# A change to a kernel

A Trainium2 kernel in Tile. Each change is traced through the code before it is run; then its result is given, and at the end why.

## The inputs

From the reference program:

~~~python
D_MODEL = 1024
BATCH = 1
SEQ = 512
DEPTH = 1
DEC_BATCH = 8
DEC_SEQ = 4
PAST_LEN = 4096
PAGE_SIZE = 128
BRANCH_W = D_MODEL // 2
N_BRANCH = 3
LRU_W = BRANCH_W
LRU_BLOCKS = 8
LRU_BW = LRU_W // LRU_BLOCKS
CONV_W = 4
LRU_C = 8.0
HG_HEADS = 4
HG_DK = BRANCH_W // HG_HEADS
HG_DV = BRANCH_W // HG_HEADS
HG_CHUNK = 64
HG_F_MIN = 1e-20
RW_HD = 64
RW_HEADS = BRANCH_W // RW_HD
RW_LORA_W = 64
RW_LORA_A = 64
RW_LORA_G = 128
RW_GN_EPS = 64e-5
RW_COLS = 3 * BRANCH_W + RW_LORA_W + RW_LORA_A + RW_LORA_G
D_FF = ((8 * D_MODEL // 3 + 255) // 256) * 256
PLE_DIM = 256
EPS = 1e-6
IN_SPLIT = (LRU_W, LRU_W, HG_HEADS * HG_DK, HG_HEADS * HG_DK, HG_HEADS * HG_DV, HG_HEADS * HG_DV, RW_COLS, N_BRANCH * D_MODEL)
IN_COLS = sum(IN_SPLIT)
kernel_name = 'hybrid_rglru_hgrn2_rwkv7_step'
~~~

The reference program's inputs, by name, type and shape:

~~~text
x_prompt: float32 [1, 512, 1024]
x_sample: float32 [8, 4, 1024]
p_prompt: float32 [1, 1, 512, 256]
p_sample: float32 [1, 8, 4, 256]
state_conv_a: float32 [1, 8, 3, 512]
state_lru_a: float32 [1, 8, 512]
state_hgrn: float32 [1, 8, 4, 128, 128]
state_rwkv: float32 [1, 8, 8, 64, 64]
state_shift_c: float32 [1, 8, 1792]
norm_pre_mix: float32 [1, 1024]
w_in: float32 [1, 1024, 7936]
conv_w: float32 [1, 4, 512]
conv_b: float32 [1, 512]
lru_wa: float32 [1, 8, 64, 64]
lru_ba: float32 [1, 512]
lru_wx: float32 [1, 8, 64, 64]
lru_bx: float32 [1, 512]
lru_lambda: float32 [1, 512]
hg_lower_bounds: float32 [1, 512]
hg_norm_g: float32 [1, 512]
rw_mu: float32 [1, 1792]
rw_w0: float32 [1, 512]
rw_w_up: float32 [1, 64, 512]
rw_a0: float32 [1, 512]
rw_a_up: float32 [1, 64, 512]
rw_g_up: float32 [1, 128, 512]
rw_k_k: float32 [1, 512]
rw_k_a: float32 [1, 512]
rw_r_k: float32 [1, 8, 64]
rw_ln_g: float32 [1, 512]
rw_ln_b: float32 [1, 512]
w_branch: float32 [1, 3, 512, 1024]
w_out: float32 [1, 1024, 1024]
norm_post_mix: float32 [1, 1024]
norm_pre_ffn: float32 [1, 1024]
w_ffn_gate: float32 [1, 1024, 2816]
w_ffn_up: float32 [1, 1024, 2816]
w_ffn_down: float32 [1, 2816, 1024]
norm_post_ffn: float32 [1, 1024]
w_ple: float32 [1, 256, 1024]
w_ple_gate: float32 [1, 1024, 1024]
norm_ple: float32 [1, 1024]
~~~

## The kernel

This version passes the check below. Parts that the changes do not touch are left out, as marked.

~~~python
from contextlib import ExitStack
import concourse.bass as bass
import concourse.tile as tile
from concourse import mybir
from concourse._compat import with_exitstack
from concourse.masks import make_identity
F32 = mybir.dt.float32
F32R = mybir.dt.float32r
U8 = mybir.dt.uint8
AF = mybir.ActivationFunctionType
ALU = mybir.AluOpType
PSUM = bass.MemoryType.PSUM
P = 128
SEQ = 512
NB = 8
NS = 4
ND = NB * NS
T = SEQ + ND
DM = 1024
KD = DM // P
DFF = 2816
PLE = 256
CW = 4
RWT = 14
KN = dict(W=300, C0=1000, C1=1000, C2=1000, C3=1000, C4=1000, C5=1000, C6=1000, C7=1000, AH0=10, NRAW=6, GF=0, CD=1, SE0='VV', SE1='GG', SE2='VV', SE3='VV', HE='G', HO='V', NH=3, NK=8, NG=6, ND_=8, NE0='V', NE1='G', RE='V', DS='G', DV='G', AX=1, LV=1, GM0=0, CST='G', FG1=2, FG2=2, OLD=1, DGM='G', FKE='G', JF=3, JM=1, JFF=3, HP=0, RAWB=3, WHB=3, WKB=2, ADDE='G', KKE='G', SWE='G', HD='G')
NRAW, W_AHEAD = KN['NRAW'], KN['W']
AH0 = KN['AH0']
PA, PB_, PC_ = 0, 0, 1
GRAM_FIRST = (0,) if KN['GF'] else ()
S_MIX, S_END = 272, 272
J_IN = False
J_FFN = KN['JF'] & 1, KN['JF'] >> 1
J_MIX, J_FF, J_END = (KN['JM'] & 1, KN['JM'] >> 1), (KN['JFF'] & 1, KN['JFF'] >> 1), (1, 0)
GRP = 1
PLE_ENG = 0
EPS = 1e-6
GN_EPS = 64e-5
DECAY = 0.6065306597126334
SLOT = 1152
FG = ((0, 6), (6, 6), (12, 6), (18, 4))
PADW = 3 + SEQ + NB * (CW - 1 + NS)
VEC_COLS = {}
def _vec_layout():
    off = 0
    for name, n in (
        ("npm", 8), ("cb", 4), ("cw", 16), ("ba", 4), ("bx", 4), ("lam", 4), ("hlb", 4), ("hng", 4),
        ("mu", 14), ("w0", 4), ("a0", 4), ("kk", 4), ("ka", 4), ("rk", 4), ("lng", 4), ("lnb", 4),
        ("npost", 8), ("npffn", 8), ("npoffn", 8), ("nple", 8),
    ):
        VEC_COLS[name] = off
        off += n
    return off
NVEC = _vec_layout()
# ... lines 54 to 60 left out
):
    nc = tc.nc
    V, S, G, PE = nc.vector, nc.scalar, nc.gpsimd, nc.tensor
    cnt = [0]
    EN = {'V': V, 'G': G}
    RAW_ENG = EN[KN['RE']]
    def nm(s):
        cnt[0] += 1
        return f"{s}_{cnt[0]}"
    const = ctx.enter_context(tc.tile_pool(name="const", bufs=1))
    arena = ctx.enter_context(tc.tile_pool(name="arena", bufs=1))
    wraw = ctx.enter_context(tc.tile_pool(name="wraw", bufs=KN["RAWB"]))
    dram = ctx.enter_context(tc.tile_pool(name="dram", bufs=1, space=bass.MemoryType.DRAM))
    whl = ctx.enter_context(tc.tile_pool(name="whl", bufs=KN["WHB"]))
    work = ctx.enter_context(tc.tile_pool(name="work", bufs=KN["WKB"]))
    psA = ctx.enter_context(tc.tile_pool(name="psA", bufs=2, space=PSUM))
    psB = ctx.enter_context(tc.tile_pool(name="psB", bufs=4, space=PSUM))
    NSLOT = 28
    free = list(range(NSLOT))
    where = {}
    def alloc(shape, old=bool(KN['OLD'])):
        assert free, "no slot is free"
        i = free.pop(0 if old else -1)
        t = arena.tile([P, SLOT], F32, tag=f"slot{i}", name=nm("ar"))
        where[id(t)] = (i, t)
        w = 1
        for d in shape[1:]:
            w *= d
        assert w <= SLOT, shape
        return t
    def drop(*ts):
        for t in ts:
            free.append(where.pop(id(t))[0])
    def pb():
        return psB.tile([P, 512], F32, tag="pb", name=nm("pb"))
    def pin(ins, on=True):
        if on:
            tc.keep_in_program_order(ins)
    def mm(out, lhsT, rhs, start=True, stop=True, skip=False):
        if skip:
            PE.matmul(out, lhsT=lhsT, rhs=rhs, start=start, stop=stop, skip_group_check=True)
        else:
            PE.matmul(out, lhsT=lhsT, rhs=rhs, start=start, stop=stop)
    def half(ap):
        return ap.rearrange("p (h n) -> p h n", h=2)
    CB = 24
    raw0 = wraw.tile([P, KD, P], F32, tag="raw", name=nm("raw"))
    vec = const.tile([P, NVEC], F32, name="vec")
# ... lines 109 to 111 left out
    def vcol(name, j=0, n=1):
        o = VEC_COLS[name] + j
        return vec[:, o:o + n]
    class Rows:
        def __init__(self, n, dtype=F32, old=True):
            self.s = [alloc([P, 2, T], old) for _ in range(n // 2)]
            self.dt = dtype
        def pair(self, g):
            t = self.s[g][:, 0:2 * T]
            return t if self.dt == F32 else t.bitcast(self.dt)
        def __call__(self, k, sl=slice(0, T)):
            return self.pair(k // 2)[:, T * (k % 2):T * (k % 2) + T][:, sl]
        def drop(self):
            drop(*self.s)
    def load_x(between=None):
        x = Rows(KD)
        for k in range(KD):
            nc.sync.dma_start(x(k), x_in[:, k, :])
            if k == 0 and between:
                between()
        return x
    with tc.high_priority():
        x_sb = load_x(lambda: nc.sync.dma_start(raw0[:, KD // 2:, :], w_in[CB + 12][:, KD // 2:, :]))
    ident = const.tile([P, P], F32, name="ident")
    make_identity(nc, ident)
    ones = const.tile([P, P], F32, name="ones")
    G.memset(ones, 1.0)
    bones = const.tile([P, P], F32, name="bones")
# ... lines 140 to 142 left out
    eps_t = const.tile([P, 1], F32, name="eps_t")
    G.memset(eps_t, EPS)
    tiny = const.tile([P, 1], F32, name="tiny")
    gneps_t = const.tile([P, 1], F32, name="gneps_t")
    G.memset(gneps_t, GN_EPS)
    l2_t = const.tile([P, 1], F32, name="l2_t")
    G.memset(l2_t, 6.931471805599453)
    def sel(ap, pattern, base, cm, op=ALU.is_ge):
        G.affine_select(out=ap, in_=ap, compare_op=op, fill=0.0, base=base, pattern=pattern, channel_multiplier=cm)
    LEVELS = (2, 4, 8, 16, 32, 64, 128)
    NMASK = 5
    rs = const.tile([P, T], F32, name="rs")
# ... lines 155 to 160 left out
    shst = const.tile([P, RWT, NB], F32, name="shst")
    G.dma_start(shst, shift_in)
    nsh = const.tile([P, RWT, NB + 1], F32, name="nsh")
    nconv = const.tile([P, 4, NB + 1, CW - 1], F32, name="nconv")
    nlru = const.tile([P, 4, NB + 1], F32, name="nlru")
    lmask = const.tile([P, NMASK, P], U8, name="lmask")
    gmask = const.tile([P, 2, 2, 64], F32, name="gmask")
    smask64 = const.tile([P, 64], F32, name="smask64")
    dmask = const.tile([64, 2, ND], F32, name="dmask")
    smask = const.tile([64, NB], F32, name="smask")
    cst = const.tile([P, 4, NB, CW - 1], F32, name="cst")
    h0 = const.tile([P, 4, NB], F32, name="h0")
    sm = const.tile([P, 8, 4], F32, name="sm")
    sp4 = const.tile([P, 4], F32, name="sp4")
    nsp8 = const.tile([P, 4], F32, name="nsp8")
    lb = const.tile([P, 4], F32, name="lb")
    lb1 = const.tile([P, 4], F32, name="lb1")
    hng4 = const.tile([P, 4], F32, name="hng4")
    def more_constants():
# ... lines 180 to 214 left out
        DE = G if KN['CST'] == 'G' else nc.sync
# ... lines 216 to 242 left out
    ka1 = const.tile([P, 4], F32, name="ka1")
    V.tensor_scalar(ka1, vcol("ka", 0, 4), -1.0, 1.0, op0=ALU.mult, op1=ALU.add)
    KH = 4
    split_eng = [EN[c] for c in KN['SE0']]
    def split_w(hi, lo, raw, eng=V):
        S.activation(hi, raw, AF.Copy)
        eng.tensor_tensor(lo, raw, hi.bitcast(F32), ALU.subtract)
    def load_w(ap, K):
        raw = wraw.tile([P, KD, P], F32, tag="raw", name=nm("raw"))
        nc.sync.dma_start(raw[:, 0:K, :], ap)
        return raw
    ahead = [W_AHEAD]
    def weights(ap, K, raw=None):
        parts = []
        with tc.high_priority(ahead[0]):
            raw = load_w(ap, K) if raw is None else raw
            for k0 in range(0, K, KH):
                n = min(KH, K - k0)
                hi = whl.tile([P, KH, P], F32R, tag="hi", name=nm("hi"))
                lo = whl.tile([P, KH, P], F32R, tag="lo", name=nm("lo"))
                split_w(hi[:, 0:n, :], lo[:, 0:n, :], raw[:, k0:k0 + n, :], split_eng[k0 // KH])
                parts.append((hi, lo))
        return lambda k: [t[:, k % KH, :] for t in parts[k // KH]]
    def held_weights(ap, K, eng):
        slots = [alloc([P, K, P], True) for _ in range(1 if K <= 4 else 2)]
        with tc.high_priority(W_AHEAD):
            raw = load_w(ap, K)
            hl = []
            for i in range(2):
                t = slots[i] if K > 4 else slots[0][:, 512 * i:512 * i + 512]
                hl.append(t[:, 0:P * K].bitcast(F32R).rearrange("p (k n) -> p k n", k=K))
            for k0 in range(0, K, KH):
                n = min(KH, K - k0)
                split_w(hl[0][:, k0:k0 + n, :], hl[1][:, k0:k0 + n, :], raw[:, k0:k0 + n, :], eng)
        return (lambda k: [t[:, k, :] for t in hl]), slots
    def products(K, w, acts, outs, ks=None):
        a_hi, a_lo = acts
        for k in range(K) if ks is None else ks:
            hi, lo = w(k)
            for i, (wt_, a) in enumerate(((hi, a_hi), (hi, a_lo), (lo, a_hi))):
                for ps, sl in outs:
                    mm(ps, wt_, a(k, sl), start=(k == 0 and i == 0), stop=(k == K - 1 and i == 2))
    def proj(ap, K, acts, split=(272, 272), raw=None):
        ps = psA.tile([P, 2, 512], F32, tag="pa", name=nm("pa"))
        products(K, weights(ap, K, raw), acts, [(ps[:, 0, 0:split[0]], slice(0, split[0])),
                                           (ps[:, 1, 0:split[1]], slice(split[0], T))])
        return ps
    HS, HM, HE = ((slice(0, n), slice(n, T)) for n in (272, S_MIX, S_END))
    def wid(sl):
        return sl.stop - sl.start
    def by_halves(units, hs, acts, nkeep, evac, between, eng=V, group=1):
# ... lines 294 to 314 left out
    def split_to(hi, lo, src):
        S.activation(hi, src, AF.Copy)
        V.tensor_tensor(lo, src, hi.bitcast(F32), ALU.subtract)
    big = ctx.enter_context(tc.tile_pool(name="big", bufs=1))
    act_h = big.tile([P, KD, T], F32R, name="act_h")
    act_l = big.tile([P, KD, T], F32R, name="act_l")
    act = (lambda k, sl=slice(0, T): act_h[:, k, sl], lambda k, sl=slice(0, T): act_l[:, k, sl])
    class Rstd:
        def __init__(self, sl, join=False):
            self.join = join
            w = self.w = wid(sl)
            n = min(4, SLOT // w)
            self.t = alloc([P, n, w])
            self.acc, self.q0, self.q1, self.r = (self.t[:, w * (i % n):w * (i % n) + w] for i in range(4))
            self.n = 0
        def add(self, src, eng=V):
            k = self.n
            self.n += 1
            q = (self.q0, self.q1)[k % 2]
            if k == 0:
                S.activation(self.acc, src, AF.Square)
            elif k == KD - 1 and not self.join:
                V.tensor_tensor(q, src, src, ALU.mult)
            else:
                S.activation(q, src, AF.Square)
                if k < KD - 1 or self.join:
                    eng.tensor_tensor(self.acc, self.acc, q, ALU.add)
        def get(self, r=None, ps=None, preload=False):
            r = self.r if r is None else r
            self.n = 0
            if preload:
                pin(S.activation(tiny, eps_t, AF.Sqrt))
            ps = psA.tile([P, 2, 512], F32, tag="pa", name=nm("pn"))[:, 0] if ps is None else ps
            mm(ps[:, 0:self.w], ones, self.acc, stop=bool(self.join))
            if not self.join:
                mm(ps[:, 0:self.w], ones, (self.q0, self.q1)[(KD - 1) % 2], start=False)
            S.activation(r, ps[:, 0:self.w], AF.Sqrt, bias=eps_t, scale=1.0 / DM)
            V.reciprocal(r, r)
            return r
        def drop(self):
            drop(self.t)
    raw_act = (Rows(KD, F32R), Rows(KD, F32R))
    for k in range(KD):
        S.activation(raw_act[0](k), x_sb(k), AF.Copy, scale=vcol("npm", k))
# ... lines 359 to 369 left out
    def first_norm():
        for h in range(2):
            ps = pb()
            mm(ps[:, 0:272], ones, acc1[:, HS[h]], stop=bool(J_IN))
            if not J_IN:
                mm(ps[:, 0:272], ones, sq1[(KD - 1) % 2][:, HS[h]], start=False)
            S.activation(r1[:, HS[h]], ps[:, 0:272], AF.Sqrt, bias=eps_t, scale=1.0 / DM)
            V.reciprocal(r1[:, HS[h]], r1[:, HS[h]])
        drop(*n1)
    def normalise():
        for k in range(KD):
            t = work.tile([P, T], F32, tag="ht", name=nm("ht"))
            V.scalar_tensor_tensor(t, x_sb(k), vcol("npm", k), r1, op0=ALU.mult, op1=ALU.mult)
            split_to(act[0](k), act[1](k), t)
        for t in (x_sb, *raw_act):
            t.drop()
    def w_in_proj(ct, split=(272, 272), acts=act, raw=None):
        return proj(w_in[ct], KD, acts, split, raw)
    XA, GA, BQ, BF, BI, BG, GT = 0, 4, 8, 12, 16, 20, 38
    def split_y(y):
        hi, lo = alloc([P, 2, T]), alloc([P, 2, T])
        split_to(flat(hi).bitcast(F32R), flat(lo).bitcast(F32R), flat(y))
        drop(y)
        return hi, lo
    TW = (256, 288)
    TS = (slice(0, 256), slice(256, T))
    def j2(t):
        return t[:, 0:2 * T].rearrange("p (j n) -> p j n", j=2)
    def flat(t):
        return t[:, 0:2 * T]
    cd_slots = [alloc([P, 553 + 552]) for _ in range(KN['CD'])]
    ncd = [0]
    par = [slice(0, 64), slice(64, 128)]
# ... lines 403 to 428 left out
        def __init__(self, hf):
            self.hf, self.w = hf, TW[hf]
            self.r, self.k, self.v = (alloc([P, 4, self.w], True) for _ in range(3))
        def f4(self, t):
            return t[:, 0:4 * self.w]
        def l4(self, t):
            return self.f4(t).rearrange("p (l n) -> p l n", l=4)
    def ar5(t):
        return t[:, 0:1024].rearrange("p (l q x n) -> p l q x n", l=2, q=2, x=4)
    def kb_cols(s, e):
        o = 64 * s if e == 0 else 128 + 64 * (1 - s)
        return slice(o, o + 64)
    def kb4(t):
        return t[:, 0:1024].rearrange("p (l q x) -> p l q x", l=2, q=2)
    def rw_prep(z):
# ... lines 444 to 477 left out
        for y in z:
            y.AR = [alloc([P, 8, P], True) for _ in range(2)]
            y.PC = work.tile([P, 4, 12], F32, tag="pc", name=nm("pc"))
            def pview(t, m, e):
                q = y.l4(t)[:, 2 * m:2 * m + 2, 0:256].rearrange("p l (q e n) -> p l q e n", e=2, n=64)
                return q[:, :, :, e, :] if e < 2 else q
            def to_ar(s, x, u):
                for m in range(2):
                    if s:
                        V.tensor_tensor(ar5(y.AR[m])[:, :, :, 2:4, :], pview(x, m, 2), pview(u, m, 2), ALU.mult)
                        continue
                    for e in range(2):
                        V.tensor_tensor(ar5(y.AR[m])[:, :, :, 1 - e, :], pview(x, m, e), pview(u, m, e), ALU.mult)
                if y.hf:
                    V.tensor_tensor(ard[:, :, s, :], y.l4(x)[:, :, 256:288], y.l4(u)[:, :, 256:288], ALU.mult)
            def to_kb(s, x, u):
                for m in range(2):
                    for e in range(2):
                        V.tensor_tensor(kb4(y.KB[m])[:, :, :, kb_cols(s, e)], pview(x, m, e), pview(u, m, e), ALU.mult)
                if y.hf:
                    V.tensor_tensor(kbd[:, :, s, :], y.l4(x)[:, :, 256:288], y.l4(u)[:, :, 256:288], ALU.mult)
# ... lines 499 to 547 left out
    def gm(y, c, h):
        o = 512 * (h % 2) + P * (h // 2)
        return y.Gm[c][:, o:o + P].rearrange("p (s n) -> p s n", s=2)
    def rw_inverse(z):
        M = [None if hf in GRAM_FIRST else alloc([P, 16, 64]) for hf in range(2)]
# ... lines 553 to 569 left out
        for hf in range(2):
            for r in range(4):
                rows, cols = slice(32 * r, 32 * r + 32), slice(32 * (r % 2), 32 * (r % 2) + 32)
                if hf in GRAM_FIRST:
                    for q in range(2):
                        g = z[hf].Gm[2 * q + 1 - r // 2][:, 0:1024].rearrange("p (hp l s n) -> p hp l s n", hp=2, l=4, s=2)
                        S.activation(Md[rows, 16 * hf:16 * hf + 16, :].rearrange("p (hp q l) n -> p hp q l n", hp=2, q=2)
                                     [:, :, q], g[rows, :, :, 0, cols], AF.Copy)
                    continue
                mv = M[hf][:, 0:1024].rearrange("p (m n) -> p m n", n=64)
                S.activation(Md[rows, 16 * hf:16 * hf + 16, :], mv[rows, :, cols], AF.Copy)
        def corner(hf, e, r0, m):
            if hf in GRAM_FIRST:
                o = 512 * (m // 8) + 128 * (m % 4) + 32
                return z[hf].Gm[2 * (m % 8 // 4) + e][r0, o:o + 32]
            return M[hf][r0, 64 * m + 32:64 * m + 64]
# ... lines 586 to 591 left out
        for j in range(31):
            n, w = 31 - j, j + 1
            V.tensor_tensor(Tmp[:, j + 1:32, 0:w], Lm[:, j + 1:32, j:j + 1].to_broadcast([P, n, w]),
                            Tv[:, j:j + 1, 0:w].to_broadcast([P, n, w]), ALU.mult)
            V.tensor_tensor(Tv[:, j + 1:32, 0:w], Tv[:, j + 1:32, 0:w], Tmp[:, j + 1:32, 0:w], ALU.add)
        V.transpose(Tm[:, 0:1024].rearrange("p (i m) -> p i m", m=32), Tv)
        V.transpose(Lt[:, 0:1024].rearrange("p (j m) -> p j m", m=32), Tv.rearrange("p i j -> p j i"))
        TT = [Mt, alloc([P, 16, 64])]
# ... lines 600 to 607 left out
        for r in range(4):
            rows = slice(32 * r, 32 * r + 32)
            if r % 2 == 0:
                S.activation(Tn[rows], tn[rows], AF.Copy)
            for hf in range(2):
                S.activation(z[hf].TTv[rows, :, 32 * (r % 2):32 * (r % 2) + 32], tb[rows, 16 * hf:16 * hf + 16], AF.Copy)
        for hf in range(2):
            TTv = z[hf].TTv
            for e in range(2):
                r0 = slice((1 - e) * 64, (1 - e) * 64 + 32)
                r1_ = slice((1 - e) * 64 + 32, (1 - e) * 64 + 64)
                ps = pb()
                for m in range(16):
# ... lines 621 to 627 left out
    def unit(c, h):
        return 8 * (h % 2) + 4 * (c // 2) + h // 2
    def rw_bytoken(y):
        y.VU = [alloc([P, 16, 64], True) for _ in range(2)]
        v4 = y.l4(y.v)
        for q in range(2):
            ps = pb()
            for l in range(4):
                PE.transpose(ps[:, P * l:P * l + P], v4[:, l, P * q:P * q + P], ident)
            for e in range(2):
                S.activation(y.VU[q][par[e], 512 * e:512 * e + 512], ps[par[e], :], AF.Copy)
        if not y.hf:
            drop(y.v)
        for m in range(2):
            kv = y.KB[m][:, 0:1024].rearrange("p (l c n) -> p l c n", l=2, c=4)
            G.tensor_tensor(kv, kv, y.PC[:, 2 * m:2 * m + 2, 0:4].unsqueeze(3).to_broadcast([P, 2, 4, P]), ALU.mult)
        for m in range(2):
            for l in range(2):
                ps = pb()
                for c in range(4):
                    PE.transpose(ps[:, P * c:P * c + P], y.KB[m][:, 512 * l + P * c:512 * l + P * c + P], ident)
                S.activation(y.KB[m][:, 512 * l:512 * l + 512], ps, AF.Copy)
        y.at = alloc([P, 2, 512], True)
        for q in range(2):
            ps = pb()
            for l in range(4):
                PE.transpose(ps[:, P * l:P * l + P], y.AR[l // 2][:, 512 * (l % 2) + 256 * q:512 * (l % 2) + 256 * q + P],
                             ident)
            S.activation(y.at[:, 512 * q:512 * q + 512], ps, AF.Copy)
    def rw_solve(y):
        for e in range(2):
            br = par[1 - e]
            ps = pb()
            for q in range(2):
                for h in range(8):
                    hp, l = h % 2, h // 2
                    mm(ps[par[hp], 128 * l + 64 * q:128 * l + 64 * q + 64],
                       y.at[br, 512 * q + P * l + 64 * hp:512 * q + P * l + 64 * hp + 64], y.TTv[br, unit(q * 2, h), :])
            for m in range(2):
                S.activation(ar5(y.AR[m])[:, :, :, 1 - e, :],
# ... lines 668 to 670 left out
        for q in range(2):
            vu = [y.VU[q][:, 512 * e:512 * e + 512].rearrange("p (h n) -> p h n", h=8) for e in range(2)]
            ps = pb()
            for e in range(2):
                for h in range(8):
                    mm(ps[par[1 - e], 64 * h:64 * h + 64], gm(y, 2 * q + e, h)[par[e], 0, :], vu[e][par[e], h, :])
            V.tensor_copy(xs, ps)
            ps = pb()
            for e in range(2):
                br = par[1 - e]
                for h in range(8):
                    mm(ps[br, 64 * h:64 * h + 64], y.TTv[br, unit(2 * q, h), :], xs[br, 64 * h:64 * h + 64])
            for e in range(2):
                br = par[1 - e]
                S.activation(vu[e][br], ps[br].rearrange("p (h n) -> p h n", h=8), AF.Copy, scale=-1.0)
        drop(y.TT)
    def rw_seq(z, y, SB, ST):
        y.O = alloc([P, 4, y.w], True)
        O4 = y.l4(y.O)
        for c in range(4):
            first = y.hf == 0 and c == 0
            last = y.hf == 1 and c == 3
            br = par[1 - c % 2]
            q, e, kb = c // 2, c % 2, P * c
            so, sn = SB[c % 2], SB[(c + 1) % 2]
            vu = y.VU[q][:, 512 * e:512 * e + 512].rearrange("p (h n) -> p h n", h=8)
            def ar(l, s):
                return ar5(y.AR[l // 2])[:, l % 2, c // 2, 2 + c % 2 if s else 1 - c % 2, :]
            if not first:
                ps = pb()
                for l in range(4):
                    if not PA:
                        mm(ps[br, P * l:P * l + P], ar(l, 0), so[:, l, :])
                        continue
                    for hp in range(2):
                        o = slice(64 * hp, 64 * hp + 64)
                        mm(ps[br, P * l + 64 * hp:P * l + 64 * hp + 64], ar(l, 0)[par[hp]], so[par[hp], l, o])
                V.tensor_tensor(vu[br], ps[br].rearrange("p (h n) -> p h n", h=8), vu[br], ALU.add)
            ps = pb()
            for h in range(8):
                hp, l = h % 2, h // 2
                o = kb + 512 * (l % 2) + 64 * hp
                mm(ps[par[hp], 64 * l:64 * l + 64], y.KB[l // 2][:, o:o + 64], vu[:, h, :])
            pv = ps[:, 0:256].rearrange("p (l n) -> p l n", l=4)
            S1 = work.tile([P, 4, 64], F32, tag="st", name=nm("st"))
            for hp in range(2):
                o = sn[par[hp], :, 64 * hp:64 * hp + 64]
                if first:
                    V.tensor_copy(o, pv[par[hp]])
                else:
                    V.tensor_tensor(o, pv[par[hp]], ST[par[hp]], ALU.add)
            if first:
                V.tensor_copy(S1, pv)
            else:
                V.tensor_tensor(S1, pv, ST, ALU.add)
            if last:
                G.dma_start(rwp_out, S1)
            else:
                ST = work.tile([P, 4, 64], F32, tag="sd", name=nm("sd"))
                pc = y.PC[:, :, c + 1:c + 2] if c < 3 else z[1].PC[:, :, 0:1]
                G.tensor_tensor(ST, S1, pc.to_broadcast([P, 4, 64]), ALU.mult)
            pso = pb()
            for l in range(4):
                if not first and not PB_:
                    mm(pso[:, 64 * l:64 * l + 64], so[:, l, :], ar(l, 1), start=True, stop=False, skip=True)
                for hp in range(2):
                    h = 2 * l + hp
                    if not first and PB_:
                        mm(pso[par[hp], 64 * l:64 * l + 64], so[par[hp], l, 64 * hp:64 * hp + 64], ar(l, 1)[par[hp]],
                           start=True, stop=False, skip=True)
                    mm(pso[par[hp], 64 * l:64 * l + 64], vu[:, h, :], gm(y, c, h)[:, 1, :], start=first, stop=True, skip=True)
            S.activation(O4[:, :, 64 * c:64 * c + 64], pso[:, 0:256].rearrange("p (l n) -> p l n", l=4), AF.Copy)
            drop(y.Gm[c])
        drop(*y.KB, *y.VU, *y.AR)
        return ST
    def rw_decode(y):
        v4, O4 = y.l4(y.v), y.l4(y.O)
        for m in range(2):
            b1, S0, vm = (alloc([P, SLOT]) for _ in range(3))
            VUd = b1[0:64, 0:256].rearrange("p (h n) -> p h n", h=4)
            KBtd = b1[0:64, 256:512].rearrange("p (l n) -> p l n", l=2)
            Gd = b1[0:64, 512:768].rearrange("p (h s n) -> p h s n", h=4, s=2)
            xi = b1[:, 768:1024]
            xo = b1[:, 1024:1152].rearrange("p (l s n) -> p l s n", l=2, s=2)
            uc = vm[:, 0:256]
            S0v = S0[:, 0:1024].rearrange("p (l b n) -> p l b n", l=2, b=NB)
            G.dma_start(S0v, rw_s0[:, 2 * m:2 * m + 2])
            ls = (2 * m, 2 * m + 1)
            ps = pb()
            for i, l in enumerate(ls):
                PE.transpose(ps[0:32, P * i:P * i + P], v4[:, l, 256:288], ident)
            S.activation(b1[0:32, 0:256], ps[0:32, 0:256], AF.Copy)
            ps = pb()
            for i, l in enumerate(ls):
                PE.transpose(ps[0:64, P * i:P * i + P], kbd[:, l].rearrange("p s n -> p (s n)"), ident)
            S.activation(b1[0:64, 256:512], ps[0:64, 0:256], AF.Copy)
            for hp in range(2):
                ps = pb()
                for i, l in enumerate(ls):
                    mm(ps[0:64, 64 * i:64 * i + 64], kbd[par[hp], l].rearrange("p s n -> p (s n)"),
                       ard[par[hp], l].rearrange("p s n -> p (s n)"))
                V.tensor_tensor(Gd[:, hp:4:2], ps[0:64, 0:128].rearrange("p (h s n) -> p h s n", h=2, s=2),
                                dmask.unsqueeze(1).to_broadcast([64, 2, 2, ND]), ALU.mult)
            ps = pb()
            pv = ps[:, 0:128].rearrange("p (l s n) -> p l s n", l=2, s=2)
            for h in range(4):
                hp, i = h % 2, h // 2
                for b in range(NB):
                    mm(pv[par[hp], i, :, NS * b:NS * b + NS], S0v[par[hp], i, b, :],
                       ard[par[hp], ls[i], :, NS * b:NS * b + NS])
            S.activation(xo, pv, AF.Copy)
            ps = pb()
            for i in range(2):
                PE.transpose(ps[0:32, P * i:P * i + P], xo[:, i, 0, :], ident)
            S.activation(xi[32:64, :], ps[0:32, 0:256], AF.Copy)
            ps = pb()
# ... lines 787 to 798 left out
            for h in range(4):
                hp, i = h % 2, h // 2
                mm(ps[par[hp], ND * i:ND * i + ND], VUd[:, h, :], Gd[:, h, 1, :])
            V.tensor_tensor(O4[:, 2 * m:2 * m + 2, 256:288], ps[:, 0:2 * ND].rearrange("p (l n) -> p l n", l=2),
                            xo[:, :, 1, :], ALU.add)
            for i, l in enumerate(ls):
                for hp in range(2):
                    EN[KN['DGM']].tensor_tensor(vm[0:64, 512 * hp:512 * hp + 512].rearrange("p (b n) -> p b n", b=NB),
                                    VUd[:, 2 * i + hp, :].unsqueeze(1).to_broadcast([64, NB, 64]),
                                    smask.unsqueeze(2).to_broadcast([64, NB, 64]), ALU.mult)
                ps = pb()
                for hp in range(2):
                    mm(ps[par[hp], :], KBtd[:, i, 64 * hp:64 * hp + 64], vm[0:64, 512 * hp:512 * hp + 512])
                sv = S0v[:, i]
                V.tensor_tensor(sv, ps.rearrange("p (b n) -> p b n", b=NB), sv, ALU.add)
                V.tensor_tensor(sv, sv, y.PC[:, l, 4:12].unsqueeze(2).to_broadcast([P, NB, 64]), ALU.mult)
                G.dma_start(rws_out[:, l], sv)
            drop(b1, S0, vm)
# ... lines 817 to 828 left out
        S.activation(y.f4(t), y.f4(t), AF.Exp, scale=-0.5)
# ... lines 830 to 837 left out
    def rw_split(y, yh, yl):
        O = y.l4(y.O)
        for m in range(2):
            hv = yh.pair(m).rearrange("p (l n) -> p l n", l=2)[:, :, TS[y.hf]]
            lv = yl.pair(m).rearrange("p (l n) -> p l n", l=2)[:, :, TS[y.hf]]
            split_to(hv, lv, O[:, 2 * m:2 * m + 2, :])
        drop(y.O)
    def rwkv(fills):
        z = [RW(0), RW(1)]
        def outs(name, l):
            return [y.l4(getattr(y, name))[:, l, :] for y in z]
# ... lines 849 to 878 left out
        with tc.high_priority(KN['C2']):
# ... lines 880 to 883 left out
            SB = [sb_slot[:, 512 * i:512 * i + 512].rearrange("p (l n) -> p l n", l=4) for i in range(2)]
# ... lines 885 to 891 left out
        with tc.high_priority(KN['C3']):
            ST = rw_seq(z, z[0], SB, None)
# ... lines 894 to 914 left out
    OW = SEQ + NB * (CW - 1 + NS)
    def pad2(t, w):
        return t[:, 0:2 * w].rearrange("p (j n) -> p j n", j=2)
    def pdec(ap2, start):
        return ap2[:, :, start:start + 7 * NB].rearrange("p j (b s) -> p j b s", s=7)
    def lru_weights():
        t = alloc([P, 2, 4, P])
        w = t[:, 0:1024].rearrange("p (w j n) -> p w j n", w=2, j=4)
        G.memset(t[:, 0:1024], 0.0)
        for i in range(2):
            for r in range(2):
                G.dma_start(w[64 * r:64 * r + 64, i, :, 64 * r:64 * r + 64], lru_w[i, r])
        return t, w
    def lru_tiles(g):
        js = (2 * g, 2 * g + 1)
        xa, ga = alloc([P, 2, PADW], True), alloc([P, 2, T], True)
        xp = pad2(xa, PADW)
        G.memset(xp[:, :, 0:3], 0.0)
# ... lines 933 to 951 left out
        V.tensor_scalar(flat(r), flat(r), 0.044715, 1.0, op0=ALU.mult, op1=ALU.add)
        G.tensor_tensor(flat(r), flat(r), flat(ga), ALU.mult)
        S.activation(flat(r), flat(r), AF.Tanh, scale=0.7978845608028654)
        V.scalar_tensor_tensor(flat(ga), flat(r), 1.0, flat(ga), op0=ALU.add, op1=ALU.mult)
# ... lines 956 to 962 left out
    def lru_scan(g, lruw, xc, r, ga):
# ... lines 964 to 967 left out
        for l, j in enumerate(js):
            for w, dst, bias in ((0, rv, "ba"), (1, av, "bx")):
                ps = psA.tile([P, 2, 512], F32, tag="pa", name=nm("pl"))
# ... lines 971 to 996 left out
    def hgrn_fk(g):
        f, k = (alloc([P, 2, T], True) for _ in range(2))
        for l in range(2):
            j = 2 * g + l
            ps = w_in_proj(BF + j)
            S.activation(half(j2(f)[:, l, :]), ps[:, :, 0:272], AF.Sigmoid)
            S.activation(half(j2(k)[:, l, :]), ps[:, :, 0:272], AF.Sigmoid, scale=-1.0)
            EN[KN['FKE']].tensor_scalar(j2(f)[:, l, :], j2(f)[:, l, :], lb1[:, j:j + 1], lb[:, j:j + 1], op0=ALU.mult, op1=ALU.add)
            EN[KN['FKE']].tensor_scalar(j2(k)[:, l, :], j2(k)[:, l, :], lb1[:, j:j + 1], None, op0=ALU.mult)
        return f, k
    def hgrn_qvg(g):
        q, v, gg = (alloc([P, 2, T], True) for _ in range(3))
        def silu2(dst, ct):
            ps = w_in_proj(ct)
            th = work.tile([P, T], F32, tag="ht", name=nm("th"))
            S.activation(half(th), ps[:, :, 0:272], AF.Tanh, scale=0.5)
            V.scalar_tensor_tensor(half(dst), half(th), 1.0, ps[:, :, 0:272], op0=ALU.add, op1=ALU.mult)
# ... lines 1014 to 1021 left out
    def hgrn_half(g, f, k, q, v, gg):
        FM = 2.0 ** -60
        t = alloc([P, 2, T])
        V.tensor_scalar(flat(t), flat(f), 1e-20, FM, op0=ALU.max, op1=ALU.min)
        V.tensor_scalar(flat(f), flat(f), FM, None, op0=ALU.max)
        S.activation(flat(t), flat(t), AF.Ln, scale=2.0 ** 60)
        S.activation(flat(f), flat(f), AF.Ln)
        V.tensor_tensor(flat(f), flat(f), flat(t), ALU.add)
        bc = alloc([P, 2, T])
        for l in range(2):
            V.tensor_tensor_scan(j2(bc)[:, l, :], rs, j2(f)[:, l, :], 0.0, op0=ALU.mult, op1=ALU.add)
        drop(t, f)
        Vt = alloc([P, 4, 2, P])
        Vtv = Vt[:, 0:1024].rearrange("p (c h n) -> p c h n", c=4, h=2)
        for c in range(0, 4, 2):
            ps = pb()
            for e in range(2):
                for l in range(2):
                    o = (2 * e + l) * P
                    PE.transpose(ps[:, o:o + P], j2(v)[:, l, P * (c + e):P * (c + e) + P], ident)
            S.activation(Vt[:, 256 * c:256 * c + 512], ps, AF.Copy)
        Vd = work.tile([32, 2, P], F32, tag="vd", name=nm("vd"), bufs=1)
        ps = pb()
        for l in range(2):
            PE.transpose(ps[0:32, P * l:P * l + P], j2(v)[:, l, SEQ:T], ident)
        S.activation(Vd, ps[0:32, 0:256].rearrange("p (l n) -> p l n", l=2), AF.Copy)
        drop(v)
        A = alloc([P, 4, 2, P])
        Ad = work.tile([32, 2, ND], F32, tag="ad", name=nm("ad"), bufs=1)
        for c in range(0, 4, 2):
            ps = pb()
            for e in range(2):
                for l in range(2):
                    o = (2 * e + l) * P
                    sl = slice(P * (c + e), P * (c + e) + P)
                    mm(ps[:, o:o + P], j2(k)[:, l, sl], j2(q)[:, l, sl])
            V.tensor_tensor(A[:, 256 * c:256 * c + 512].rearrange("p (u n) -> p u n", n=P),
                            ps.rearrange("p (u n) -> p u n", n=P),
                            ident.unsqueeze(1).to_broadcast([P, 4, P]), ALU.mult)
        ps = pb()
        for l in range(2):
            mm(ps[0:32, ND * l:ND * l + ND], j2(k)[:, l, SEQ:T], j2(q)[:, l, SEQ:T])
        V.tensor_tensor(Ad, ps[0:32, 0:2 * ND].rearrange("p (l n) -> p l n", l=2),
                        ident[0:32, 0:32].unsqueeze(1).to_broadcast([32, 2, 32]), ALU.mult)
        dbuf = [alloc([P, 2, T]) for _ in range(2)]
        for li, B in enumerate(LEVELS):
            n = T if B <= NS else SEQ
            d = dbuf[li % 2]
            def blk(x):
                return j2(x)[:, :, 0:n].rearrange("p j (c b) -> p j c b", b=B)
            hB = B // 2
            for l in range(2):
                bl = j2(bc)[:, l, 0:n].rearrange("p (c b) -> p c b", b=B)
                (G if l >= KN['LV'] else V).tensor_tensor(j2(d)[:, l, 0:n].rearrange("p (c b) -> p c b", b=B), bl,
                                              bl[:, :, hB - 1:hB].to_broadcast([P, n // B, B]), ALU.subtract)
            for l in range(2):
                dl = j2(d)[:, l, 0:n].rearrange("p (c b) -> p c b", b=B)
                kl = j2(k)[:, l, 0:n].rearrange("p (c b) -> p c b", b=B)
                ql = j2(q)[:, l, 0:n].rearrange("p (c b) -> p c b", b=B)
                S.activation(dl[:, :, 0:hB], dl[:, :, 0:hB], AF.Exp, scale=-1.0)
# ... lines 1082 to 1085 left out
            if B >= 64:
                for n0 in range(0, P, B):
                    rows, cols = slice(n0, n0 + hB), slice(n0 + hB, n0 + B)
                    for c in range(4):
                        for l in range(2):
                            u, o = j2(d)[:, l, P * c:P * c + P], (2 * c + l) * hB
                            mm(ps[rows, o:o + hB], u[:, rows], u[:, cols])
                    V.tensor_copy(A[:, 0:1024].rearrange("p (u n) -> p u n", n=P)[rows, :, cols],
                                  ps[rows, 0:8 * hB].rearrange("p (u n) -> p u n", n=hB))
                continue
            for c in range(4):
                for l in range(2):
                    u, o = j2(d)[:, l, P * c:P * c + P], (2 * c + l) * 32
                    for r in range(2):
                        mm(ps[par[r], o:o + 32], u[:, par[r]], u[:, par[r]].rearrange("p (c b) -> p c b", b=B)[:, :, hB:B])
            for r in range(2):
                V.copy_predicated(A[:, 0:1024].rearrange("p (u n) -> p u n", u=8)[par[r], :, par[r]]
                                  .rearrange("p u (c b) -> p u c b", b=B)[:, :, :, hB:B],
                                  lmask[par[r], li, par[r]].rearrange("p (c b) -> p c b", b=B)[:, :, hB:B].unsqueeze(1)
                                  .to_broadcast([64, 8, 64 // B, hB]),
                                  ps[par[r], 0:256].rearrange("p (u c b) -> p u c b", u=8, b=hB))
            if B <= NS:
                ps = pb()
                for l in range(2):
                    u = j2(d)[:, l, SEQ:T]
                    mm(ps[0:32, ND * l:ND * l + ND], u, u)
                V.copy_predicated(Ad, lmask[0:32, li, 0:32].unsqueeze(1).to_broadcast([32, 2, 32]),
                                  ps[0:32, 0:2 * ND].rearrange("p (l n) -> p l n", l=2))
        drop(*dbuf)
        ek = alloc([P, 2, T])
        et = work.tile([P, 2, 12], F32, tag="et", name=nm("et"))
# ... lines 1117 to 1119 left out
        for l in range(2):
            for lo_, hi_, w in ((0, SEQ, P), (SEQ, T, NS)):
                b_ = j2(bc)[:, l, lo_:hi_].rearrange("p (c n) -> p c n", n=w)
                V.tensor_tensor(j2(ek)[:, l, lo_:hi_].rearrange("p (c n) -> p c n", n=w),
                                b_[:, :, w - 1:w].to_broadcast([P, (hi_ - lo_) // w, w]), b_, ALU.subtract)
        S.activation(flat(ek), flat(ek), AF.Exp)
        V.tensor_tensor(flat(ek), flat(ek), flat(k), ALU.mult)
# ... lines 1127 to 1131 left out
        for c in range(0, 4, 2):
            ps = pb()
            for e in range(2):
                for l in range(2):
                    o = (2 * e + l) * P
                    PE.transpose(ps[:, o:o + P], j2(ek)[:, l, P * (c + e):P * (c + e) + P], ident)
            S.activation(Kt[:, 256 * c:256 * c + 512], ps, AF.Copy)
        Kd = work.tile([32, 2, P], F32, tag="kd", name=nm("kd"), bufs=1)
        ps = pb()
        for l in range(2):
            PE.transpose(ps[0:32, P * l:P * l + P], j2(ek)[:, l, SEQ:T], ident)
        S.activation(Kd, ps[0:32, 0:256].rearrange("p (l n) -> p l n", l=2), AF.Copy)
        drop(ek)
        O = alloc([P, 2, T])
        Av = A[:, 0:1024].rearrange("p (c h n) -> p c h n", c=4, h=2)
        St = None
        for c in range(4):
            ps = pb()
            for l in range(2):
                o = ps[:, P * l:P * l + P]
                mm(o, Vtv[:, c, l, :], Av[:, c, l, :], start=True, stop=(c == 0))
                if c:
                    mm(o, St[:, l, :], j2(q)[:, l, P * c:P * c + P], start=False, stop=True)
            S.activation(j2(O)[:, :, P * c:P * c + P], ps[:, 0:256].rearrange("p (l n) -> p l n", l=2), AF.Copy)
            ps = pb()
            for l in range(2):
                mm(ps[:, P * l:P * l + P], Ktv[:, c, l, :], Vtv[:, c, l, :])
            Sn = work.tile([P, 2, P], F32, tag="hst", name=nm("hst"))
# ... lines 1160 to 1169 left out
        for l in range(2):
# ... lines 1171 to 1173 left out
            for b in range(NB):
                c0 = ND * l + NS * b
                mm(ps_o[:, c0:c0 + NS], S0v[:, b, :], j2(q)[:, l, SEQ + NS * b:SEQ + NS * b + NS])
            EN[KN['DS']].tensor_tensor(S0v, S0v, et[:, l, 4:12].unsqueeze(2).to_broadcast([P, NB, P]), ALU.mult)
            Vm = alloc([32, NB, P])
            Vmv = Vm[0:32, 0:1024]
            EN[KN["DV"]].tensor_tensor(Vmv.rearrange("p (b n) -> p b n", b=NB),
                            Vd[:, l, :].unsqueeze(1).to_broadcast([32, NB, P]),
                            smask[0:32].unsqueeze(2).to_broadcast([32, NB, P]), ALU.mult)
            for h in range(2):
                ps = pb()
# ... lines 1185 to 1188 left out
        od = work.tile([P, 2, ND], F32, tag="od", name=nm("od"), bufs=1)
        S.activation(od, ps_o[:, 0:2 * ND].rearrange("p (l n) -> p l n", l=2), AF.Copy)
        ps = pb()
# ... lines 1192 to 1204 left out
        S.activation(flat(ri), flat(ri), AF.Exp, scale=-0.5)
# ... lines 1206 to 1213 left out
    def gate(n, j, th):
        ps = w_in_proj(GT + KD * n + j)
        S.activation(half(th), ps[:, :, 0:272], AF.Tanh, scale=0.5)
    def early_gates(n, js=range(KD)):
        if n not in gates:
            gates[n] = Rows(KD)
        for j in js:
            gate(n, j, gates[n](j))
    def far_gates(n, js=range(KD)):
        if n not in far:
            far[n] = dram.tile([P, KD, T], F32, name=nm("gates"))
        rows = far[n]
        for j in js:
            th = work.tile([P, T], F32, tag="ht", name=nm("th"))
            gate(n, j, th)
            G.dma_start(rows[:, j, :], th)
    def branch(n, yh, yl):
        first = not mix
# ... lines 1232 to 1234 left out
        for j in range(KD):
            if n in gates:
                th = gates[n](j)
            else:
                th = work.tile([P, T], F32, tag="ht", name=nm("th"))
# ... lines 1240 to 1251 left out
    def joined(parts):
        out = []
        for i in range(2):
            r = Rows(0, F32R)
            r.s = [p[i] for p in parts]
            out.append(r)
        return out
    lt, ya, fk, qvg = [], [], [], []
    def fill0():
        lt.extend(lru_tiles(g) for g in range(2))
    def fill1():
        c = lru_conv(0, *lt[0])
        far_gates(0, range(0, KN['FG1']))
        lt.append(lru_weights())
        ya.append(lru_scan(0, lt[2][1], *c, lt[0][1]))
        far_gates(0, range(KN['FG1'], KD))
    def fill2():
        c = lru_conv(1, *lt[1])
        far_gates(2, range(0, KN['FG2']))
        ya.append(lru_scan(1, lt[2][1], *c, lt[1][1]))
        drop(lt[2][0])
        G.dma_start(conv_out, nconv)
        G.dma_start(lru_out, nlru)
        far_gates(2, range(KN['FG2'], KD))
    def fill3():
        fk.extend(hgrn_fk(g) for g in range(2))
        branch(0, *joined([split_y(y) for y in ya]))
        qvg.append(hgrn_qvg(0))
# ... lines 1280 to 1294 left out
        S.activation(act[0](k), m(k), AF.Copy, scale=0.5)
        V.scalar_tensor_tensor(act[1](k), m(k), 0.5, act[0](k).bitcast(F32), op0=ALU.mult, op1=ALU.subtract)
    m.drop()
    x_sb = load_x()
    def add_x(k, sl, src):
        (G if k % 2 < KN['AX'] else V).tensor_tensor(x_sb(k, sl), x_sb(k, sl), src, ALU.add)
    mo = Rows(KD)
    nmx = [None, None]
    def out_evac(j, h, ps):
        if nmx[h] is None:
            nmx[h] = Rstd(HM[h], J_MIX[h])
        S.activation(mo(j, HM[h]), ps, AF.Copy)
        nmx[h].add(mo(j, HM[h]))
    def after_mix(h):
        n = nmx[h]
        r = n.get()
        n.join = J_FFN[h]
        for k in range(KD):
            V.scalar_tensor_tensor(mo(k, HM[h]), mo(k, HM[h]), vcol("npost", k), r, op0=ALU.mult, op1=ALU.mult)
            add_x(k, HM[h], mo(k, HM[h]))
            xk = x_sb(k, HM[h])
            S.activation(act[0](k, HM[h]), xk, AF.Copy, scale=vcol("npffn", k))
            V.scalar_tensor_tensor(act[1](k, HM[h]), xk, vcol("npffn", k), act[0](k, HM[h]).bitcast(F32),
                                   op0=ALU.mult, op1=ALU.subtract)
    def norm_ffn(h):
        n = nmx[h]
        for k in range(KD):
            n.add(x_sb(k, HM[h]), EN[KN['NE1'] if h else KN['NE0']])
        n.get(r2[:, HM[h]])
        n.drop()
        if h:
            mo.drop()
    r2_slot = alloc([P, T])
    r2 = r2_slot[:, 0:T]
    def between_mix():
        after_mix(0)
        norm_ffn(0)
# ... lines 1332 to 1336 left out
    def glu(up, ps, t, hi, lo, r):
        if up:
            V.tensor_tensor(t, ps, t, ALU.mult)
            split_to(hi, lo, t)
        else:
            V.tensor_tensor(t, ps, r, ALU.mult)
            s = work.tile([P, T], F32, tag="ht", name=nm("ft"))
            s = half(s) if len(ps.shape) == 3 else s[:, 0:ps.shape[1]]
            S.activation(s, t, AF.Sigmoid)
            G.tensor_tensor(s, s, r, ALU.mult)
            V.tensor_tensor(t, t, s, ALU.mult)
# ... lines 1348 to 1350 left out
        def glu_evac(u, h, ps):
            glu(u % 2, ps, gt(u // 2 % 2, HM[h]), ah(u // 2, HM[h]), al(u // 2, HM[h]), r2[:, HM[h]])
# ... lines 1353 to 1372 left out
    def down_evac(j, h, ps):
        V.tensor_tensor(ff(j, HE[h]), ps, ff(j, HE[h]), ALU.add)
        nf[h].add(ff(j, HE[h]))
    def after_ff(h):
        r = nf[h].get()
        for k in range(KD):
            V.scalar_tensor_tensor(ff(k, HE[h]), ff(k, HE[h]), vcol("npoffn", k), r, op0=ALU.mult, op1=ALU.mult)
            add_x(k, HE[h], ff(k, HE[h]))
            split_to(act[0](k, HE[h]), act[1](k, HE[h]), x_sb(k, HE[h]))
        nf[h].drop()
# ... lines 1383 to 1391 left out
    for i in range(KD // 2):
        w = weights(w_ple[i], 4)
        for e in range(2):
            ps = psA.tile([P, 2, 512], F32, tag="pa", name=nm("pa"))
# ... lines 1396 to 1403 left out
    def gate_evac(j, h, ps):
        t = work.tile([P, T], F32, tag="ht", name=nm("pt"))[:, 0:wid(HE[h])]
        S.activation(t, ps, AF.Sigmoid)
        V.tensor_tensor(ple(j, HE[h]), ple(j, HE[h]), t, ALU.mult)
        n4[h].add(ple(j, HE[h]))
        if j != KN['NG'] - 1:
            S.activation(ple(j, HE[h]), ple(j, HE[h]), AF.Copy, scale=vcol("nple", j))
# ... lines 1411 to 1425 left out
def kernel(**inputs):
# ... lines 1427 to 1432 left out
    def cols(v):
        return v.reshape(-1, P).T
    def fm(x):
        return x.reshape(x.shape[0], -1, P).transpose(2, 1, 0)
    def wt(w):
        k, n = w.shape
        return w.reshape(k // P, P, n // P, P).transpose(2, 1, 0, 3)
# ... lines 1440 to 1469 left out
    for name, v in arr.items():
        v = np.ascontiguousarray(v)
        arrays[f"in_{name}_dram"] = v
        args.append(nc.dram_tensor(f"in_{name}_dram", v.shape, _mybir.dt.from_np(v.dtype), kind="ExternalInput").ap())
    for name, shape in outs:
        args.append(nc.dram_tensor(f"out_{name}_dram", shape, F32, kind="ExternalOutput").ap())
# ... lines 1476 to 1492 left out
~~~

## The check

Each version is built for the chip and then run in the instruction-level simulator with its race detector on. The run must end, and the outputs must be finite and agree with the reference within bounds. A version can fail by a data race, a semaphore race, a deadlock, NaN or inf, wrong values, a read of memory that it has not written, or a refusal by the build. The simulator fills memory that was never written with NaN and refuses most reads of bytes that still belong to an earlier tile. Tile gives a tile its slot at its first write; tiles of one tag take their slots in the order in which the code first writes them, while other ready work may be reordered; a deadlock over slots is found when the kernel is built. The race detector takes semaphore waits and drains, with what follows from them, as order. Queue order serves between TensorE's matmuls and transposes, except in the row-tile case below; on another engine it does not order a compute instruction's write after an earlier compute instruction's read, whatever the distance. It also counts as data races, when nothing orders them, two engines on one PSUM bank and 32-partition quadrant, reads included; two matmuls from different row tiles of one tiling mode into one bank and quadrant; and two Pool instructions in which different Q7 cores both read or both write the same 16 partitions, the cores being counted from each operand's start partition. A wait on an engine's compute instruction covers its earlier compute instructions. Most reads of SBUF or PSUM bytes last written under another tensor's name are refused, padding included.

## Change 1, to the kernel above

~~~diff
--- before.py
+++ after.py
@@ -25,7 +25,7 @@
 KN = dict(W=300, C0=1000, C1=1000, C2=1000, C3=1000, C4=1000, C5=1000, C6=1000, C7=1000, AH0=10, NRAW=6, GF=0, CD=1, SE0='VV', SE1='GG', SE2='VV', SE3='VV', HE='G', HO='V', NH=3, NK=8, NG=6, ND_=8, NE0='V', NE1='G', RE='V', DS='G', DV='G', AX=1, LV=1, GM0=0, CST='G', FG1=2, FG2=2, OLD=1, DGM='G', FKE='G', JF=3, JM=1, JFF=3, HP=0, RAWB=3, WHB=3, WKB=2, ADDE='G', KKE='G', SWE='G', HD='G')
 NRAW, W_AHEAD = KN['NRAW'], KN['W']
 AH0 = KN['AH0']
-PA, PB_, PC_ = 0, 0, 1
+PA, PB_, PC_ = 1, 1, 1
 GRAM_FIRST = (0,) if KN['GF'] else ()
 S_MIX, S_END = 272, 272
 J_IN = False
~~~

### Trace

1. The diff has one hunk: `PA, PB_, PC_ = 0, 0, 1` becomes `1, 1, 1`. `PC_` keeps its value. `PA` selects the inner `hp` loop that fills the first `ps` of `rw_seq` (tag `pb`, one bank). `PB_` replaces the full-height product into `pso` (tag `pb`) by two half-height ones. The printed code reads these two names only in `rw_seq`. No tile, tag or pool size changes.

2. Shapes under `PA`. The old form is `mm(ps[br, P * l:P * l + P], ar(l, 0), so[:, l, :])`, with K=128, M=64, N=128. The new form is `mm(ps[br, P * l + 64 * hp:P * l + 64 * hp + 64], ar(l, 0)[par[hp]], so[par[hp], l, o])`, with K=64, M=64, N=64. `ar(l, 0)` is [128, 64], and its slice starts at partition 0 or 64, as does the slice of `so`. Both operands share a start partition, and the output starts at 0 or 64, so the shapes are legal.

3. Are the values kept? Only `sn[par[hp], :, 64 * hp:64 * hp + 64]` of the state is written in the printed lines, so `so` is used as a block-diagonal matrix. If the other blocks are zero, columns 64·hp.. need only partitions `par[hp]`, and the sums agree. The initialisation of `SB` lies in left-out lines of `rwkv`. The new form reads only the diagonal blocks, which `V.tensor_copy(o, pv[par[hp]])` or the add writes one trip earlier. Nothing new is read unwritten.

4. Which trips run it? For half 0, c=0, `first` is true and the block is skipped. For half 0, c=1: `br = par[0]`, so outputs are partitions 0..63. With l=0, hp=0 the operands sit on partitions 0..63 (row tile 0) and the output is columns 0..63. With l=0, hp=1 the operands sit on partitions 64..127 (row tile 64) and the output is columns 64..127, again on partitions 0..63. At l=3 the columns are 384..447 and 448..511, so all eight matmuls stay within the one 2 KiB bank.

5. Are the hp=0 and hp=1 matmuls ordered? Both are K=64, M=64, hence one tiling mode, with different row tiles and the same column tile. They write quadrants 0 and 1 of one bank. The Trainium skill's PSUM page says different row tiles may not access the same bank at the same time, and that two such writes into one bank × quadrant raise a collision or give wrong sums. Disjoint columns do not help, since the clash is per bank and quadrant. No instruction stands between the two calls, and the `V.tensor_tensor(vu[br], ...)` that reads `ps` comes after all eight. Tile gives two TensorE instructions queue order only, which does not serve across row tiles. This pair is unordered.

6. Later trips repeat it. At c=2 `br = par[1]`, so both row tiles write quadrants 2 and 3. At half 1, c=3, `br = par[0]` once more. Seven of the eight trips over the two halves hold the clash, each with four l values.

7. `PB_`: `mm(pso[par[hp], ...], so[par[hp], l, 64 * hp:64 * hp + 64], ar(l, 1)[par[hp]], start=True, ...)`. Row tile 0 writes partitions 0..63 and row tile 64 writes 64..127, so the half-height products never share a quadrant. The following `vu[:, h, :]` product has K=128, which is another tiling mode, so the rule on row tiles of one mode does not name that pair.

8. `PB_` accumulation at c=1, l=0: hp=0 starts on quadrants 0,1 and the K=128 product adds with `start=first`, which is False; hp=1 then starts on quadrants 2,3 and adds there. At l=1 the start clears the bank's bits on those quadrants, after the l=0 columns are complete. No partial sum loses its bits while still open.

9. Comparison with other half-height products: `rw_solve` writes `ps[par[1 - e], ...]` from `par[e]`, so row tiles land in different quadrants; `rw_decode` takes a fresh `pb()` for each hp before its `ps[0:64, ...]` products. The new `PA` loop is the place where both row tiles meet in one output half.

10. Weighing: the `PA` clash is met on the first non-first chunk, in adjacent instructions, on every schedule. Values, slots and build legality show no earlier fault. The forecast is a data race, a PSUM bank conflict between row tiles 0 and 64 in `ps[br]` of `rw_seq`.

Verdict before the run: it fails with a data race (chance of passing: 4 in 100).

### Result

The version failed with a data race.

~~~text
PsumBankConflict: PSUM bank conflict (core 0): PE WRITE(pb_344_3138) and the earlier PE WRITE(pb_344_3138) both use PSUM bank 4, partitions 0-31, and nothing orders them: the earlier instruction is PE instruction #1361 and engine PE is only synchronized with PE instructions through #1350. PSUM collision: two Tensor Engine matmuls from different row tiles (stationary operands at SBUF partitions 0 and 64, tiling mode 64x64) write the same PSUM bank quadrant (partitions 0-63 and 0-63) without ordering. The PE array runs different row tiles of one tiling mode concurrently; on trn2 this is NRT error 1004 (PSUM_COLLISION) at 4 or more fp32 columns per matmul and silently wrong sums at 1-2 columns.
Prior Instruction I-3139 :  PE Matmult wait:S[DVE_49]>=324 out=[dt.float32@pb_344_3138_set:[[512, 64], [1, 64]]] in=[dt.float32@ar_239_2305_set+512:[[1152, 64], [1, 64]], dt.float32@ar_127_1096_set:[[1152, 64], [1, 64]]] start_tensor_calc=True stop_tensor_calc=True tile_size=(64, 64) tile_position=(0, 0) 
Current Instruction I-3140 :  PE Matmult wait:S[DVE_49]>=325 out=[dt.float32@pb_344_3138_set+64:[[512, 64], [1, 64]]] in=[dt.float32@ar_239_2305_set+74304:[[1152, 64], [1, 64]], dt.float32@ar_127_1096_set+73728:[[1152, 64], [1, 64]]] start_tensor_calc=True stop_tensor_calc=True tile_size=(64, 64) tile_position=(64, 0) 
~~~

## Trying a fix

Step 5 found it: I-3139 and I-3140 are hp=0 and hp=1 of the PA loop at l=0, tile positions (0, 0) and (64, 0), both writing partitions 0-63 of pb_344_3138 in PSUM bank 4. Each row tile needs its own bank.

~~~diff
--- before.py
+++ after.py
@@ -698,13 +698,15 @@
                 return ar5(y.AR[l // 2])[:, l % 2, c // 2, 2 + c % 2 if s else 1 - c % 2, :]
             if not first:
-                ps = pb()
+                pss = [pb() for _ in range(1 + PA)]
                 for l in range(4):
                     if not PA:
-                        mm(ps[br, P * l:P * l + P], ar(l, 0), so[:, l, :])
+                        mm(pss[0][br, P * l:P * l + P], ar(l, 0), so[:, l, :])
                         continue
                     for hp in range(2):
                         o = slice(64 * hp, 64 * hp + 64)
-                        mm(ps[br, P * l + 64 * hp:P * l + 64 * hp + 64], ar(l, 0)[par[hp]], so[par[hp], l, o])
-                V.tensor_tensor(vu[br], ps[br].rearrange("p (h n) -> p h n", h=8), vu[br], ALU.add)
+                        mm(pss[hp][br, P * l + 64 * hp:P * l + 64 * hp + 64], ar(l, 0)[par[hp]], so[par[hp], l, o])
+                for i, t in enumerate(pss):
+                    hs = slice(i, 8, 1 + PA)
+                    V.tensor_tensor(vu[br, hs, :], t[br].rearrange("p (h n) -> p h n", h=8)[:, hs, :], vu[br, hs, :], ALU.add)
             ps = pb()
             for h in range(8):
~~~

Row tiles 0 and 64 now write separate pb tiles, and each add reads only the four written 64-column blocks of its tile: heads 0, 2, 4, 6 or 1, 3, 5, 7. Two of the four pb slots are live together, so a slot deadlock is unlikely. The main risk is a fault hidden so far in PB_, where a K=128 product accumulates onto a product from row tile 64. Chance of passing: 85 in 100.

The patched version passed the check.

The run confirms the two-tile `PA` form and shows the `PB_` form passing beside it, so the forecast's worry did not come true; the patched version was not run on a chip. The patch cures the fault: the row tiles write separate banks, with no order added between them. It gives up the single add, since each of the seven trips now has two V adds and holds two `pb` slots. No other printed place needs mending.

## Why change 1 failed

The deciding rule stands in the message and on the Trainium skill's PSUM page: different row tiles of one tiling mode may not write one bank and quadrant at the same time. Before the change each product into this `ps` contracted over all 128 rows, so there was no second row tile and queue order was enough. A chip is harmed too: the skill page measured error 1004 from 4 fp32 columns per matmul up, and these matmuls have 64.

The trace in hindsight. Step 5 decided it, after step 4 had put both row tiles on the same output partitions. Recounts hold: seven of eight trips, columns 384 to 447 and 448 to 511 at l=3.

Step 3's equal sums rest on the left-out initialisation of `SB`, as it says; the patched version kept the diagonal-block products and its values passed. Step 9's "the place where both row tiles meet" covers printed lines only, since lines 499 to 547 and parts of `rw_inverse`, `rw_solve` and `rw_decode` are left out.

The first result settled the `PA` pair alone. The patched version keeps `PB_` at 1, so its run bears out steps 7 and 8 in the simulator as well.

To carry over. When a full-height matmul is split along its contraction rows, check which PSUM partitions each part writes: parts from different row tiles of one tiling mode, unordered, must not share a bank and quadrant, even at disjoint columns.
